# A change to a kernel

A Trainium2 kernel in raw Bass. Each change is traced through the code before it is run; then its result is given, and at the end why.

## The inputs

From the reference program:

~~~python
D_MODEL = 2048
BATCH = 1
SEQ = 256
DEPTH = 1
CHUNK = 64
N_BRANCH = 4
BRANCH_WIDTH = D_MODEL // 2
POOL_WIDTH = BRANCH_WIDTH
POOL_WINDOWS = (2, 4, 8, 16)
POOL_GROUP = POOL_WIDTH // len(POOL_WINDOWS)
SSD_INNER = BRANCH_WIDTH
SSD_HEADDIM = 64
SSD_HEADS = SSD_INNER // SSD_HEADDIM
SSD_STATE = 128
SSD_GROUPS = 4
SSD_HPG = SSD_HEADS // SSD_GROUPS
SSD_CONV = 4
SSD_CONV_DIM = SSD_INNER + 2 * SSD_GROUPS * SSD_STATE
SSD_NORM_GROUPS = SSD_GROUPS
HGRN_KDIM = 128
HGRN_HEADS = BRANCH_WIDTH // HGRN_KDIM
HGRN_VDIM = BRANCH_WIDTH // HGRN_HEADS
HGRN_KEY_WIDTH = HGRN_HEADS * HGRN_KDIM
HGRN_VAL_WIDTH = HGRN_HEADS * HGRN_VDIM
MEM_TOKENS = 256
MEM_HEADS = 4
MEM_WIDTH = BRANCH_WIDTH
MEM_HEAD_DIM = MEM_WIDTH // MEM_HEADS
IN_SPLITS = (POOL_WIDTH, SSD_INNER, SSD_CONV_DIM, SSD_HEADS,
             HGRN_KEY_WIDTH, HGRN_KEY_WIDTH, HGRN_VAL_WIDTH, HGRN_VAL_WIDTH,
             MEM_WIDTH, N_BRANCH * D_MODEL)
IN_COLS = sum(IN_SPLITS)
N_EXPERTS = 64
~~~

The reference program's inputs, by name, type and shape:

~~~text
x: float32 [1, 256, 2048]
mem: float32 [1, 256, 2048]
w_in: float32 [1, 2048, 17424]
conv_w: float32 [1, 4, 2048]
conv_b: float32 [1, 2048]
dt_bias: float32 [1, 16]
a_log: float32 [1, 16]
d_skip: float32 [1, 16]
ssd_norm: float32 [1, 1024]
pool_w: float32 [1, 4, 256, 256]
pool_scale: float32 [1, 1024]
hgrn_lb: float32 [1, 1024]
hgrn_norm: float32 [1, 128]
w_mem_kv: float32 [1, 2048, 2048]
w_branch: float32 [1, 4, 1024, 2048]
w_o: float32 [1, 2048, 2048]
ln1_g: float32 [1, 2048]
ln1_b: float32 [1, 2048]
w_router: float32 [1, 2048, 64]
router_bias: float32 [1, 64]
w_exp_gate: float32 [1, 64, 2048, 256]
w_exp_up: float32 [1, 64, 2048, 256]
w_exp_down: float32 [1, 64, 256, 2048]
w_sh_gate: float32 [1, 2048, 256]
w_sh_up: float32 [1, 2048, 256]
w_sh_down: float32 [1, 256, 2048]
ln2_g: float32 [1, 2048]
ln2_b: float32 [1, 2048]
~~~

## The kernel

This version passes the check below. Parts that the changes do not touch are left out, as marked.

~~~python
import concourse.bass as bass
from concourse import mybir
from concourse.alu_op_type import AluOpType as ALU
f32 = mybir.dt.float32
f32r = mybir.dt.float32r
i32 = mybir.dt.int32
u8 = mybir.dt.uint8
ACT = mybir.ActivationFunctionType
AX = mybir.AxisListType
P = 128
D = 2048
S = 256
TT = S // P
KT = D // P
PARTS = 4
UK, UC = 8, 256
HALVES = 9
QMEM, POOL, FGT, QRY, XS, BC, OGATE, VAL, ZG = range(HALVES)
UP = 2 * HALVES
DBLK = D // UC
UM = 12
N_X = 4
N_KV = 16
# ... lines 24 to 27 left out
N_D0 = N_S0 + 4
N_UNITS = N_D0 + 2
START = 1
RAW, SPLIT = 3, 2
E = 64
TOPK, GROUPS, TOPG = 8, 8, 4
PAIRS = E // 2
CAP = 64
ROUTED_SCALE = 2.5
MASK_SCORE = -1e4
FE = 256
ALPHA = 2.0 ** 0.25
EPS = 1e-5
LEVELS = 9
NP = 28
def build_trunk(nc, units, params, hnorm, wdt, dtb, alog, poolm, poolw, xtok, lnp, wrt, rbias, wgu, wd, out):
    base = 16512
    def at(name, kb, shape, dt=f32):
        return nc.alloc_sbuf_tensor_at(name, shape, dt, offset=base + int(kb * 1024))
# ... lines 47 to 51 left out
    ident = at("ident", 88, [P, P])
    later = at("later", 88.5, [P, P])
    upto = at("upto", 89, [P, P])
    before = at("before", 89.5, [P, P])
# ... lines 56 to 113 left out
    N_CONST = 14
# ... lines 115 to 121 left out
    htok = at("h", 144, [P, TT, D])
    lng = [at("ln1_gain", 96, [P, D]), at("ln2_gain", 64, [P, D])]
    lnb = [at("ln1_bias", 104, [P, D]), at("ln2_bias", 72, [P, D])]
    bns = at("bns", 204, [P, TT, 4, 6])
# ... lines 126 to 137 left out
    EE = [P, TT, E]
# ... lines 139 to 149 left out
    acc = at("acc", 128, [P, TT, D])
    EP = E + 4
    rank = at("rank", 205.5, [P, TT, EP])
    wgt = at("wgt", 206.25, [P, TT, EP])
    slots = at("slots", 94.75, [P, CAP])
    rounds = at("rounds", 207.25, [P, 1], i32)
    rcnt = at("rcnt", 207.3125, [P, 4])
    wgu_t = [at("wgu0", 0, [P, 4, 4, 2 * FE]), at("wgu1", 160, [P, 4, 4, 2 * FE])]
    wd_t = [at("wd0", 112, [P, 2, D]), at("wd1", 96, [P, 2, D])]
    xg = at("xg", 32, [P, KT, 2 * CAP])
    yehi = at("ye_hi", 40, [P, D], f32r)
    yelo = at("ye_lo", 48, [P, D], f32r)
    pick = at("pick", 56, [P, TT, 2, CAP])
    pickw = at("pickw", 57, [P, TT, 2, CAP])
    pickT = at("pickT", 58, [P, TT, P], f32r)
    pickwT = at("pickwT", 62, [P, TT * P])
    wslot = at("wslot", 63, [P, 1])
    eth = at("eth", 59, [P, FE])
    eact = at("eact", 60, [P, FE])
    eactT = at("eactT", 61, [P, 2, P])
    bank = [nc.alloc_psum_tensor(f"bank{b}", [P, 512], f32) for b in range(8)]
    def sem(name):
        return nc.alloc_semaphore(name)
    raw_full = [sem(f"raw_full{s}") for s in range(RAW)]
    hi_done, lo_done, unit_used = sem("hi_done"), sem("lo_done"), sem("unit_used")
# ... lines 175 to 177 left out
    NH = 8
    def cnt(i, per, k):
        return i * per + k
# ... lines 181 to 209 left out
    og = {n: sem("out_" + n) for n in
         "x_in res_ok ln_in stats_ok sd_ok nrm_ok scaled_ok tr_ps hi_ok lo_ok ln_ch w_in whi_ok wlo_ok".split()}
    rt = {n: sem("router_" + n) for n in "ps sum_ok lg_ps exp_ok sel_ok rk_ps ch rounds_ok ready".split()}
    sh = {n: sem("shared_" + n) for n in "th_ok a_ok hi_ok lo_ok acc_ok ch dps".split()}
    ex = {n: sem("expert_" + n) for n in
         "gu_free wslot_ok y_split pick_ok pickw_ok ga_ps xg_act xg_dve gu_ps th_ok a_ok ch at_ps at_ok pt_ps pt_ok y_ps y_ok "
         "sc_ps acc_ok zero round_end out_ok g2".split()}
    gu_full = [sem(f"expert_gu_full{c}") for c in range(4)]
    d_full = [sem(f"expert_d_full{c}") for c in range(2)]
    VC = 35
# ... lines 220 to 225 left out
    def _(sp):
        for u in range(RAW):
            sp.dma_start(raw[u][:, :], units[u]).then_inc(raw_full[u], 16)
        sp.dma_start(wdt_raw[:, :], wdt).then_inc(dt_in, 16)
        sp.dma_start(par[:, :, :], params).then_inc(par_in, 16)
        sp.dma_start(hnw[:, 0:1], hnorm).then_inc(par_in, 16)
        sp.dma_start(dtbias[:, :], dtb).then_inc(par_in, 16)
        sp.dma_start(aneg[:, :], alog).then_inc(par_in, 16)
        with sp.Fori(1, N_UNITS // RAW) as r:
            for u in range(RAW):
                sp.wait_ge(hi_done, r * RAW + (u + 1 - RAW))
                sp.wait_ge(lo_done, r * RAW + (u + 1 - RAW))
                sp.dma_start(raw[u][:, :], units[r * RAW + u]).then_inc(raw_full[u], 16)
        def load_down(pair):
            for c in range(2):
                for j in range(2):
                    sp.dma_start(wd_t[j][:, c, :], wd[pair * 2 + j, c]).then_inc(d_full[c], 16)
        def load_pair(it, pair):
            for c in range(4):
                for j in range(2):
                    sp.wait_ge(ex["gu_free"], it * 4 + (c - 3) + START)
                    sp.dma_start(wgu_t[j][:, c, :, :], wgu[pair * 2 + j, c]).then_inc(gu_full[c], 16)
            sp.wait_ge(ex["y_ps"], it * 4 + START)
            load_down(pair)
        sp.wait_ge(sh["dps"], 8)
        sp.wait_ge(rt["rounds_ok"], 1)
        load_down(0)
        with sp.Fori(1, PAIRS) as pair:
            load_pair(pair, pair)
        n_rounds = sp.value_load(rounds[0:1, 0:1], min_val=1, max_val=4)
        with sp.If(n_rounds > 1):
            with sp.Fori(1, n_rounds) as b:
                with sp.Fori(0, PAIRS) as pair:
                    load_pair(b * PAIRS + pair, pair)
        for t in range(TT):
            for c in range(2):
                sp.wait_ge(og["scaled_ok"], 4 * TT + t * 4 + c * 2 + 2)
                sl = slice(c * 1024, (c + 1) * 1024)
                sp.dma_start(out[t * P:(t + 1) * P, sl], acc[:, t, sl]).then_inc(ex["out_ok"], 16)
        sp.wait_ge(ex["out_ok"], 32 * TT)
    started = [s[n] for n in "cv_ok cx_ps dec_ps dp_ps gs_ok kk_ok o_ps oss_ps p_ok pt_ps sc_ps vh_ok x_ok x_ps y1_ok "
                             "y_ps yh_ok yp_ps ys_ok yss_ps".split()]
# ... lines 268 to 270 left out
    def _(pool):
# ... lines 272 to 321 left out
        for t in range(TT):
            pool.dma_start(htok[:, t, :], xtok[t * P:(t + 1) * P, :]).then_inc(og["x_in"], 16)
        pool.dma_start(wrt_raw[:, :, :], wrt).then_inc(og["w_in"], 16)
        pool.dma_start(lng[0][:, :], lnp[0].partition_broadcast(P)).then_inc(og["ln_in"], 16)
        pool.dma_start(lnb[0][:, :], lnp[1].partition_broadcast(P)).then_inc(og["ln_in"], 16)
        pool.wait_ge(unit_used, N_UNITS - N_X)
        pool.dma_start(lng[1][:, :], lnp[2].partition_broadcast(P)).then_inc(ex["g2"], 16)
        pool.dma_start(lnb[1][:, :], lnp[3].partition_broadcast(P)).then_inc(ex["g2"], 16)
    @block.tensor
    def _(pe):
        pe.wait_ge(lo_done, N_X)
        pe.wait_ge(const_ok, N_CONST)
        pe.wait_ge(dt_w, 2)
# ... lines 335 to 592 left out
        pe.wait_ge(rt["rounds_ok"], 1)
        pe.wait_ge(sh["acc_ok"], 8)
        n_rounds = pe.value_load(rounds[0:1, 0:1], min_val=1, max_val=4)
        with pe.Fori(0, n_rounds) as b:
            def gather(g):
                pe.wait_ge(ex["pick_ok"], b * (PAIRS + 2) + (g + 1))
                for k4 in range(4):
                    pe.wait_ge(ex[("xg_act", "xg_dve")[k4 % 2]], b * (2 * PAIRS + 2) + (g * 2 + k4 // 2) + START)
                    for k in range(4):
                        for t in range(TT):
                            mi = nc.tensor.matmul(bank[k4 % 2][:, k * P:(k + 1) * P],
                                                  htok[:, t, (4 * k4 + k) * P:(4 * k4 + k + 1) * P],
                                                  pick[:, t, :, :].rearrange("p j s -> p (j s)"),
                                                  start=t == 0, stop=t == TT - 1)
                    mi.then_inc(ex["ga_ps"], 1)
            def scatter(i):
                for t in range(TT):
                    for c in range(4):
                        pe.wait_ge(ex["acc_ok"], b * (8 * PAIRS + 8) + i * 8 + max(0, 4 * t + c - 1) + START)
                        for j, y in enumerate((yehi, yelo)):
                            mi = nc.tensor.matmul(bank[6 + c % 2][:, :], pickT[:, t, :], y[:, c * 512:(c + 1) * 512],
                                                  start=j == 0, stop=j == 1)
                        mi.then_inc(ex["sc_ps"], 1)
            gather(0)
            with pe.Fori(0, PAIRS) as pair:
                it = b * PAIRS + pair
                pe.wait_ge(ex["xg_act"], b * (2 * PAIRS + 2) + (pair * 2 + 2) + START)
                pe.wait_ge(ex["xg_dve"], b * (2 * PAIRS + 2) + (pair * 2 + 2) + START)
                pe.wait_ge(ex["a_ok"], it + START)
                for c in range(4):
                    pe.wait_ge(gu_full[c], it * 32 + 32)
                    for k in range(4):
                        for j in range(2):
                            mi = nc.tensor.matmul(bank[3][CAP * j:CAP * j + CAP, :], xg[:, 4 * c + k, CAP * j:CAP * j + CAP],
                                                  wgu_t[j][:, c, k, :], start=c == 0 and k == 0, stop=c == 3 and k == 3)
                    mi.then_inc(ex["gu_free"], 1)
                gather(pair + 1)
                pe.wait_ge(ex["a_ok"], it + 1 + START)
                pe.wait_ge(ex["pt_ok"], it + START)
                for f in range(2):
                    mi = nc.tensor.transpose(bank[2][:, f * P:(f + 1) * P], eact[:, f * P:(f + 1) * P], ident[:, :])
                mi.then_inc(ex["at_ps"], 1)
                pe.wait_ge(ex["zero"], b * 3 + 3)
                pe.wait_ge(ex["y_split"], it * 4 + START)
                scatter(pair)
                pe.wait_ge(ex["pickw_ok"], it + 1)
                pe.wait_ge(ex["at_ok"], it + 1)
                for t in range(TT):
                    mi = nc.tensor.transpose(bank[2][:, S + t * P:S + (t + 1) * P],
                                             pickw[:, t, :, :].rearrange("p j s -> p (j s)"), ident[:, :])
                mi.then_inc(ex["pt_ps"], 1)
                for c in range(4):
                    pe.wait_ge(ex["y_split"], it * 4 + max(0, c - 1) + START)
                    for f in range(2):
                        pe.wait_ge(d_full[f], it * 32 + 32)
                        for j in range(2):
                            mi = nc.tensor.matmul(bank[4 + c % 2][CAP * j:CAP * j + CAP, :], eactT[:, f, CAP * j:CAP * j + CAP],
                                                  wd_t[j][:, f, c * 512:(c + 1) * 512], start=f == 0, stop=f == 1)
                    mi.then_inc(ex["y_ps"], 1)
            pe.wait_ge(ex["y_split"], b * (4 * PAIRS) + 4 * PAIRS + START)
            pe.wait_ge(ex["pt_ok"], b * PAIRS + PAIRS + START)
            scatter(PAIRS)
    @block.scalar
    def _(act):
# ... lines 657 to 663 left out
        def hi(n, u, count):
            act.wait_ge(raw_full[u % RAW], count)
            act.wait_ge(unit_used, n - N_X - SPLIT + 1)
            nc.scalar.activation(whi[u % SPLIT][:, :], raw[u % RAW][:, :], ACT.Copy).then_inc(hi_done, 1)
# ... lines 668 to 806 left out
        def norm_part(k):
            act.wait_ge(og["stats_ok"], k + 1)
            nc.scalar.activation(bnr[:, :, 1:2], bnr[:, :, 0:1], ACT.Sqrt).then_inc(og["sd_ok"], 1)
# ... lines 810 to 812 left out
        for k2 in range(KT // 2):
            act.wait_ge(og["tr_ps"], k2 + 1)
            nc.scalar.activation(hhi[:, 2 * k2:2 * k2 + 2, :], bank[3 + k2 % 4][:, :].rearrange("p (k t) -> p k t", k=2),
                                 ACT.Copy).then_inc(og["hi_ok"], 1)
        for n in (N_S0, N_S0 + 1):
            hi(n, n, (n // RAW + 1) * 16)
        act.wait_ge(rt["ps"], 1)
        nc.scalar.activation(rsum[:, :], bank[7][:, 0:S], ACT.Copy).then_inc(rt["sum_ok"], 1)
        for n in (N_S0 + 2, N_S0 + 3):
            hi(n, n, (n // RAW + 1) * 16)
        act.wait_ge(rt["lg_ps"], 1)
        nc.scalar.activation(score[:, :, :], bank[7][:, S:S + TT * E].rearrange("p (t e) -> p t e", t=TT), ACT.Exp,
                             scale=-1.0).then_inc(rt["exp_ok"], 1)
        hi(N_D0, N_D0, (N_D0 // RAW + 1) * 16)
        act.wait_ge(unit_used, N_D0 - 2 - N_X)
        nc.scalar.activation(sth[:, :], bank[0][:, :], ACT.Tanh, scale=0.5).then_inc(sh["th_ok"], 1)
        hi(N_D0 + 1, N_D0 + 1, ((N_D0 + 1) // RAW + 1) * 16)
        act.wait_ge(sh["a_ok"], 1)
        nc.scalar.activation(shi[:, :, :], sact[:, :].rearrange("p (c t) -> p c t", c=2), ACT.Copy).then_inc(sh["hi_ok"], 1)
        act.wait_ge(rt["rounds_ok"], 1)
        n_rounds = act.value_load(rounds[0:1, 0:1], min_val=1, max_val=4)
        with act.Fori(0, n_rounds) as b:
            def gathered(g, gu):
                act.wait_ge(ex["gu_free"], gu * 4 + START)
                for k4 in (0, 2):
                    act.wait_ge(ex["ga_ps"], b * (4 * PAIRS + 4) + (g * 4 + k4 + 1) + START)
                    nc.scalar.activation(xg[:, 4 * k4:4 * k4 + 4, :], bank[0][:, :].rearrange("p (k s) -> p k s", k=4),
                                         ACT.Copy).then_inc(ex["xg_act"], 1)
            gathered(0, b * PAIRS)
            with act.Fori(0, PAIRS) as pair:
                it = b * PAIRS + pair
                act.wait_ge(ex["gu_free"], it * 4 + 4 + START)
                nc.scalar.activation(eth[:, :], bank[3][:, 0:FE], ACT.Tanh, scale=0.5).then_inc(ex["th_ok"], 1)
                gathered(pair + 1, it + 1)
                act.wait_ge(ex["at_ps"], it + 1 + START)
                act.wait_ge(ex["y_ps"], it * 4 + START)
                nc.scalar.activation(eactT[:, :, :], bank[2][:, 0:S].rearrange("p (f s) -> p f s", f=2), ACT.Copy)\
                    .then_inc(ex["at_ok"], 1)
                act.wait_ge(ex["pt_ps"], it + 1 + START)
                act.wait_ge(ex["y_split"], it * 4 + START)
                nc.scalar.activation(pickwT[:, :], bank[2][:, S:2 * S], ACT.Copy, accum_out=wslot[:, :])\
                    .then_inc(ex["wslot_ok"], 1)
                act.wait_ge(ex["wslot_ok"], it + 1)
                act.wait_ge(ex["sc_ps"], b * (8 * PAIRS + 8) + (pair * 8 + 8))
                for c in range(4):
                    act.wait_ge(ex["y_ps"], it * 4 + (c + 1) + START)
                    nc.scalar.activation(yehi[:, c * 512:(c + 1) * 512], bank[4 + c % 2][:, :], ACT.Copy,
                                         scale=wslot[:, :]).then_inc(ex["y_ok"], 1)
        norm_part(1)
    @block.vector
    def _(dve):
        V = nc.vector
# ... lines 865 to 1126 left out
        def residual(cnt_used, cols, k):
            dve.wait_ge(unit_used, cnt_used)
            hs = htok[:, :, cols]
            V.scalar_tensor_tensor(hs, hs, ALPHA, bank[k % 3][:, :].rearrange("p (t c) -> p t c", t=TT), ALU.mult,
                                   ALU.add).then_inc(og["res_ok"], 1)
# ... lines 1132 to 1140 left out
        def lstep(ins):
            lch[0] += 1
            ins.then_inc(rt["ch"], 1)
            dve.wait_ge(rt["ch"], lch[0])
        def chunk_stats(src, c):
            for t in range(TT):
                lstep(V.bn_stats(bns[:, t, c, :], src[:, t, c * 512:(c + 1) * 512]))
        def norm_stats(k):
            for t in range(TT):
                lstep(V.bn_aggr(bna[:, t, :], bns[:, t, :, :]))
            V.tensor_scalar(bnr[:, :, 0:1], bna[:, :, 1:2], EPS, None, ALU.add).then_inc(og["stats_ok"], 1)
            dve.wait_ge(og["sd_ok"], k + 1)
            lstep(V.reciprocal(bnr[:, :, 2:3], bnr[:, :, 1:2]))
        def norm_scale(k, t, sl):
            v = (htok, acc)[k][:, t, sl]
            lstep(V.scalar_tensor_tensor(v, v, bna[:, t, 0:1], lng[k][:, sl], ALU.subtract, ALU.mult))
            V.scalar_tensor_tensor(v, v, bnr[:, t, 2:3], lnb[k][:, sl], ALU.mult, ALU.add).then_inc(og["scaled_ok"], 1)
        dve.wait_ge(og["res_ok"], 6 + START)
        for c in range(3):
            chunk_stats(htok, c)
# ... lines 1161 to 1167 left out
        chunk_stats(htok, 3)
        norm_stats(0)
        dve.wait_ge(og["ln_in"], 32)
        def h_low(k2):
            dve.wait_ge(og["hi_ok"], k2 + 1)
            sl = slice(2 * k2, 2 * k2 + 2)
            V.tensor_tensor(hlo[:, sl, :], bank[3 + k2 % 4][:, :].rearrange("p (k t) -> p k t", k=2),
                            hhi[:, sl, :].bitcast(f32), ALU.subtract).then_inc(og["lo_ok"], 1)
# ... lines 1176 to 1199 left out
        V.scalar_tensor_tensor(sact[:, :], sact[:, :], 0.5, bank[1][:, :], ALU.mult, ALU.mult).then_inc(sh["a_ok"], 1)
# ... lines 1201 to 1223 left out
        def acc_start(chunks):
            for i in chunks:
                j, t, cc = i // 4, i // 2 % 2, i % 2
                dve.wait_ge(sh["dps"], i + 1)
                sl = slice(j * 1024 + cc * 512, j * 1024 + (cc + 1) * 512)
                V.scalar_tensor_tensor(acc[:, t, sl], htok[:, t, sl], ALPHA, bank[2 + i % 5][:, :], ALU.mult, ALU.add)\
                    .then_inc(sh["acc_ok"], 1)
# ... lines 1231 to 1251 left out
        dve.wait_ge(rt["rounds_ok"], 1)
        dve.wait_ge(unit_used, N_UNITS - N_X)
        n_rounds = dve.value_load(rounds[0:1, 0:1], min_val=1, max_val=4)
        with dve.Fori(0, n_rounds) as b:
            PK = PAIRS + 2
            def choose(g):
                r = rank[:, :, bass.ds(g * 2, 2)].unsqueeze(3).broadcast_to([P, TT, 2, CAP])
                sl = slots[:, :].unsqueeze(1).unsqueeze(1).broadcast_to([P, TT, 2, CAP])
                V.tensor_tensor(pick[:, :, :, :], sl, r, ALU.is_equal).then_inc(ex["pick_ok"], 1)
            def gathered(g, used):
                dve.wait_ge(ex["gu_free"], used * 4 + START)
                for k4 in (1, 3):
                    dve.wait_ge(ex["ga_ps"], b * (4 * PAIRS + 4) + (g * 4 + k4 + 1) + START)
                    V.tensor_copy(xg[:, 4 * k4:4 * k4 + 4, :], bank[1][:, :].rearrange("p (k s) -> p k s", k=4))\
                        .then_inc(ex["xg_dve"], 1)
            def add_out(i):
                for t in range(TT):
                    for c in range(4):
                        dve.wait_ge(ex["sc_ps"], b * (8 * PAIRS + 8) + (i * 8 + 4 * t + c + 1))
                        a = acc[:, t, c * 512:(c + 1) * 512]
                        V.tensor_tensor(a, a, bank[6 + c % 2][:, :], ALU.add).then_inc(ex["acc_ok"], 1)
            dve.wait_ge(ex["ga_ps"], b * (4 * PAIRS + 4) + START)
            choose(0)
            gathered(0, b * PAIRS)
            choose(1)
            V.memset(yehi[:, :].bitcast(f32), 0.0).then_inc(ex["zero"], 1)
            V.memset(yelo[:, :].bitcast(f32), 0.0).then_inc(ex["zero"], 1)
            V.memset(pickT[:, :, :].bitcast(f32), 0.0).then_inc(ex["zero"], 1)
            with dve.Fori(0, PAIRS) as pair:
                it = b * PAIRS + pair
                dve.wait_ge(ex["th_ok"], it + 1)
                dve.wait_ge(ex["at_ps"], it + START)
                V.scalar_tensor_tensor(eact[:, :], eth[:, :], 1.0, bank[3][:, 0:FE], ALU.add, ALU.mult).then_inc(ex["ch"], 1)
                dve.wait_ge(ex["ch"], it + 1)
                V.scalar_tensor_tensor(eact[:, :], eact[:, :], 0.5, bank[3][:, FE:2 * FE], ALU.mult, ALU.mult)\
                    .then_inc(ex["a_ok"], 1)
                dve.wait_ge(ex["pt_ps"], it + START)
                r = rank[:, :, bass.ds(pair * 2, 2)].unsqueeze(3).broadcast_to([P, TT, 2, CAP])
                sl = slots[:, :].unsqueeze(1).unsqueeze(1).broadcast_to([P, TT, 2, CAP])
                V.tensor_tensor(pickw[:, :, :, :], sl, r, ALU.is_equal).then_inc(ex["round_end"], 1)
                dve.wait_ge(ex["round_end"], b * (PAIRS + 1) + (pair + 1))
                V.tensor_tensor(pickw[:, :, :, :], pickw[:, :, :, :],
                                wgt[:, :, bass.ds(pair * 2, 2)].unsqueeze(3).broadcast_to([P, TT, 2, CAP]), ALU.mult)\
                    .then_inc(ex["pickw_ok"], 1)
                gathered(pair + 1, it + 1)
                choose(pair + 2)
                dve.wait_ge(ex["acc_ok"], b * (8 * PAIRS + 8) + pair * 8 + START)
                add_out(pair)
                dve.wait_ge(ex["wslot_ok"], it + 1)
                V.tensor_scalar(pickT[:, :, :], bank[2][:, S:2 * S].rearrange("p (t s) -> p t s", t=TT), 0.0, None,
                                ALU.is_gt).then_inc(ex["pt_ok"], 1)
                for c in range(4):
                    dve.wait_ge(ex["y_ok"], it * 4 + (c + 1) + START)
                    sl = slice(c * 512, (c + 1) * 512)
                    V.scalar_tensor_tensor(yelo[:, sl], bank[4 + c % 2][:, :], wslot[:, :], yehi[:, sl].bitcast(f32),
                                           ALU.mult, ALU.subtract).then_inc(ex["y_split"], 1)
            dve.wait_ge(ex["acc_ok"], b * (8 * PAIRS + 8) + 8 * PAIRS + START)
            add_out(PAIRS)
            dve.wait_ge(ex["pick_ok"], b * PK + PK)
            dve.wait_ge(ex["pickw_ok"], b * PAIRS + PAIRS)
            dve.wait_ge(ex["sc_ps"], b * (8 * PAIRS + 8) + (8 * PAIRS + 8))
            V.tensor_scalar(rank[:, :, :], rank[:, :, :], float(CAP), None, ALU.subtract).then_inc(ex["round_end"], 1)
            dve.wait_ge(ex["round_end"], b * (PAIRS + 1) + (PAIRS + 1))
            dve.wait_ge(ex["acc_ok"], b * (8 * PAIRS + 8) + (8 * PAIRS + 8) + START)
        dve.wait_ge(ex["g2"], 32)
        for c in range(4):
            chunk_stats(acc, c)
# ... lines 1319 to 1323 left out
def _unit(w):
    return w.reshape(UK, P, UC).transpose(1, 0, 2).reshape(P, UK * UC)
def _columns(w):
    return [_unit(w[k:k + UK * P]) for k in range(0, w.shape[0], UK * P)]
def kernel(**inputs):
# ... lines 1329 to 1333 left out
    W = PARTS * UC
# ... lines 1335 to 1377 left out
    arrays = {
# ... lines 1379 to 1382 left out
        "dtb": np.broadcast_to(np.tile(v["dt_bias"][0], TT), (P, TT * 16)),
        "alog": np.broadcast_to(np.tile(v["a_log"][0], TT), (P, TT * 16)),
# ... lines 1385 to 1395 left out
    handles = [nc.dram_tensor(k, a.shape, mybir.dt.from_np(a.dtype), kind="ExternalInput").ap() for k, a in arrays.items()]
    out = nc.dram_tensor("out", (S, D), f32, kind="ExternalOutput").ap()
# ... lines 1398 to 1401 left out
~~~

## The check

Each version is built for the chip and then run in the instruction-level simulator with its race detector on. The run must end, and the outputs must be finite and agree with the reference within bounds. A version can fail by a data race, a semaphore race, a deadlock, NaN or inf, wrong values, a read of memory that it has not written, or a refusal by the build. The simulator fills memory that was never written with NaN and refuses most reads of bytes that still belong to an earlier tile.

## Change 1, to the kernel above

~~~diff
--- before.py
+++ after.py
@@ -40,6 +40,8 @@
 EPS = 1e-5
 LEVELS = 9
 NP = 28
+QUADS = PAIRS // 2
+Q4 = 4 * CAP
 def build_trunk(nc, units, params, hnorm, wdt, dtb, alog, poolm, poolw, xtok, lnp, wrt, rbias, wgu, wd, out):
     base = 16512
     def at(name, kb, shape, dt=f32):
@@ -120,8 +122,8 @@
     macc = at("macc", 200, [P, 2 * S])
     mtmp = at("mtmp", 202, [P, 2 * S])
     htok = at("h", 144, [P, TT, D])
-    lng = [at("ln1_gain", 96, [P, D]), at("ln2_gain", 64, [P, D])]
-    lnb = [at("ln1_bias", 104, [P, D]), at("ln2_bias", 72, [P, D])]
+    lng = [at("ln1_gain", 96, [P, D]), at("ln2_gain", 0, [P, D])]
+    lnb = [at("ln1_bias", 104, [P, D]), at("ln2_bias", 8, [P, D])]
     bns = at("bns", 204, [P, TT, 4, 6])
     bna = at("bna", 204.25, [P, TT, 2])
     bnr = at("bnr", 204.5, [P, TT, 4])
@@ -147,8 +149,10 @@
     wsum = at("wsum", 111.5, [P, TT, 2])
     rbias_t = at("router_bias", 95.25, [P, E])
     glt = at("group_before", 95, [P, GROUPS, GROUPS])
-    acc = at("acc", 128, [P, TT, D])
-    EP = E + 4
+    acc = [at("acc0", 32, [P, D]), at("acc1", 192, [P, D])]
+    tok_hi = at("h_tok_hi", 128, [P, TT, D], f32r)
+    tok_lo = at("h_tok_lo", 144, [P, TT, D], f32r)
+    EP = E + 8
     rank = at("rank", 205.5, [P, TT, EP])
     wgt = at("wgt", 206.25, [P, TT, EP])
     slots = at("slots", 94.75, [P, CAP])
@@ -156,17 +160,17 @@
     rcnt = at("rcnt", 207.3125, [P, 4])
     wgu_t = [at("wgu0", 0, [P, 4, 4, 2 * FE]), at("wgu1", 160, [P, 4, 4, 2 * FE])]
     wd_t = [at("wd0", 112, [P, 2, D]), at("wd1", 96, [P, 2, D])]
-    xg = at("xg", 32, [P, KT, 2 * CAP])
-    yehi = at("ye_hi", 40, [P, D], f32r)
-    yelo = at("ye_lo", 48, [P, D], f32r)
-    pick = at("pick", 56, [P, TT, 2, CAP])
-    pickw = at("pickw", 57, [P, TT, 2, CAP])
-    pickT = at("pickT", 58, [P, TT, P], f32r)
-    pickwT = at("pickwT", 62, [P, TT * P])
-    wslot = at("wslot", 63, [P, 1])
-    eth = at("eth", 59, [P, FE])
-    eact = at("eact", 60, [P, FE])
-    eactT = at("eactT", 61, [P, 2, P])
+    xg = [at(f"xg{j}", 40 + 16 * j, [P, KT, Q4]) for j in range(2)]
+    yehi = at("ye_hi", 72, [P, D], f32r)
+    yelo = at("ye_lo", 80, [P, D], f32r)
+    pick = at("pick", 200, [P, TT, 4, CAP], f32r)
+    pickw = at("pickw", 202, [P, TT, 2, CAP])
+    pickT = at("pickT", 203, [P, TT, P], f32r)
+    eth = at("eth", 90.5, [P, FE])
+    eact = at("eact", 91.5, [P, FE])
+    eactT = at("eactT", 92.5, [P, 2, P])
+    pickwT = at("pickwT", 93.5, [P, TT * P])
+    wslot = at("wslot", 207.5, [P, 1])
     bank = [nc.alloc_psum_tensor(f"bank{b}", [P, 512], f32) for b in range(8)]
     def sem(name):
         return nc.alloc_semaphore(name)
@@ -210,6 +214,7 @@
     og = {n: sem("out_" + n) for n in
          "x_in res_ok ln_in stats_ok sd_ok nrm_ok scaled_ok tr_ps hi_ok lo_ok ln_ch w_in whi_ok wlo_ok".split()}
     rt = {n: sem("router_" + n) for n in "ps sum_ok lg_ps exp_ok sel_ok rk_ps ch rounds_ok ready".split()}
+    tk = {n: sem("tokens_" + n) for n in "alpha_ok hi_ok lo_ok".split()}
     sh = {n: sem("shared_" + n) for n in "th_ok a_ok hi_ok lo_ok acc_ok ch dps".split()}
     ex = {n: sem("expert_" + n) for n in
          "gu_free wslot_ok y_split pick_ok pickw_ok ga_ps xg_act xg_dve gu_ps th_ok a_ok ch at_ps at_ok pt_ps pt_ok y_ps y_ok "
@@ -257,11 +262,14 @@
             with sp.Fori(1, n_rounds) as b:
                 with sp.Fori(0, PAIRS) as pair:
                     load_pair(b * PAIRS + pair, pair)
+        sp.wait_ge(ex["gu_free"], n_rounds * (4 * PAIRS) + (START - 2))
+        sp.dma_start(lng[1][:, :], lnp[2].partition_broadcast(P)).then_inc(ex["g2"], 16)
+        sp.dma_start(lnb[1][:, :], lnp[3].partition_broadcast(P)).then_inc(ex["g2"], 16)
         for t in range(TT):
             for c in range(2):
                 sp.wait_ge(og["scaled_ok"], 4 * TT + t * 4 + c * 2 + 2)
                 sl = slice(c * 1024, (c + 1) * 1024)
-                sp.dma_start(out[t * P:(t + 1) * P, sl], acc[:, t, sl]).then_inc(ex["out_ok"], 16)
+                sp.dma_start(out[t * P:(t + 1) * P, sl], acc[t][:, sl]).then_inc(ex["out_ok"], 16)
         sp.wait_ge(ex["out_ok"], 32 * TT)
     started = [s[n] for n in "cv_ok cx_ps dec_ps dp_ps gs_ok kk_ok o_ps oss_ps p_ok pt_ps sc_ps vh_ok x_ok x_ps y1_ok "
                              "y_ps yh_ok yp_ps ys_ok yss_ps".split()]
@@ -324,9 +332,11 @@
         pool.dma_start(wrt_raw[:, :, :], wrt).then_inc(og["w_in"], 16)
         pool.dma_start(lng[0][:, :], lnp[0].partition_broadcast(P)).then_inc(og["ln_in"], 16)
         pool.dma_start(lnb[0][:, :], lnp[1].partition_broadcast(P)).then_inc(og["ln_in"], 16)
-        pool.wait_ge(unit_used, N_UNITS - N_X)
-        pool.dma_start(lng[1][:, :], lnp[2].partition_broadcast(P)).then_inc(ex["g2"], 16)
-        pool.dma_start(lnb[1][:, :], lnp[3].partition_broadcast(P)).then_inc(ex["g2"], 16)
+        for t in range(TT):
+            pool.wait_ge(tk["alpha_ok"], TT)
+            pool.wait_ge(tk["hi_ok"], t + 1)
+            nc.gpsimd.tensor_tensor(tok_lo[:, t, :], htok[:, t, :], tok_hi[:, t, :].bitcast(f32), ALU.subtract)\
+                .then_inc(tk["lo_ok"], 1)
     @block.tensor
     def _(pe):
         pe.wait_ge(lo_done, N_X)
@@ -594,64 +604,79 @@
         pe.wait_ge(sh["acc_ok"], 8)
         n_rounds = pe.value_load(rounds[0:1, 0:1], min_val=1, max_val=4)
         with pe.Fori(0, n_rounds) as b:
-            def gather(g):
-                pe.wait_ge(ex["pick_ok"], b * (PAIRS + 2) + (g + 1))
-                for k4 in range(4):
-                    pe.wait_ge(ex[("xg_act", "xg_dve")[k4 % 2]], b * (2 * PAIRS + 2) + (g * 2 + k4 // 2) + START)
-                    for k in range(4):
-                        for t in range(TT):
-                            mi = nc.tensor.matmul(bank[k4 % 2][:, k * P:(k + 1) * P],
-                                                  htok[:, t, (4 * k4 + k) * P:(4 * k4 + k + 1) * P],
-                                                  pick[:, t, :, :].rearrange("p j s -> p (j s)"),
-                                                  start=t == 0, stop=t == TT - 1)
-                    mi.then_inc(ex["ga_ps"], 1)
-            def scatter(i):
-                for t in range(TT):
+            pe.wait_ge(tk["lo_ok"], TT)
+            def gather_block(i, j, before):
+                pe.wait_ge(ex[("xg_act", "xg_dve")[j % 2]], b * (2 * PAIRS + 4) + before + START)
+                for k in range(2):
+                    o = bank[j % 2][:, k * Q4:(k + 1) * Q4]
+                    sl = slice((2 * i + k) * P, (2 * i + k + 1) * P)
+                    for t in range(TT):
+                        for x, h in enumerate((tok_hi, tok_lo)):
+                            mi = nc.tensor.matmul(o, h[:, t, sl], pick[:, t, :, :].rearrange("p j s -> p (j s)"),
+                                                  start=t == 0 and x == 0, stop=t == TT - 1 and x == 1)
+                mi.then_inc(ex["ga_ps"], 1)
+            def scatter(i, chunks):
+                for j in chunks:
+                    t, c = j // 4, j % 4
+                    pe.wait_ge(ex["acc_ok"], b * (8 * PAIRS + 8) + i * 8 + max(0, j - 1) + START)
+                    for x, y in enumerate((yehi, yelo)):
+                        mi = nc.tensor.matmul(bank[6 + c % 2][:, :], pickT[:, t, :], y[:, c * 512:(c + 1) * 512],
+                                              start=x == 0, stop=x == 1)
+                    mi.then_inc(ex["sc_ps"], 1)
+            pe.wait_ge(ex["pick_ok"], b * (QUADS + 2) + 1)
+            for j in range(8):
+                gather_block(j, j, j // 2)
+            with pe.Fori(0, PAIRS // 4) as four:
+                for u in range(4):
+                    pair = four * 4 + u
+                    it = b * PAIRS + pair
+                    buf, half = xg[u // 2], u % 2
+                    if half == 0:
+                        pe.wait_ge(ex["xg_act"], b * (2 * PAIRS + 4) + (pair * 2 + 4) + START)
+                        pe.wait_ge(ex["xg_dve"], b * (2 * PAIRS + 4) + (pair * 2 + 4) + START)
+                        pe.wait_ge(ex["pick_ok"], b * (QUADS + 2) + (four * 2 + (u // 2 + 2)))
+                    pe.wait_ge(ex["a_ok"], it + START)
                     for c in range(4):
-                        pe.wait_ge(ex["acc_ok"], b * (8 * PAIRS + 8) + i * 8 + max(0, 4 * t + c - 1) + START)
-                        for j, y in enumerate((yehi, yelo)):
-                            mi = nc.tensor.matmul(bank[6 + c % 2][:, :], pickT[:, t, :], y[:, c * 512:(c + 1) * 512],
-                                                  start=j == 0, stop=j == 1)
-                        mi.then_inc(ex["sc_ps"], 1)
-            gather(0)
-            with pe.Fori(0, PAIRS) as pair:
-                it = b * PAIRS + pair
-                pe.wait_ge(ex["xg_act"], b * (2 * PAIRS + 2) + (pair * 2 + 2) + START)
-                pe.wait_ge(ex["xg_dve"], b * (2 * PAIRS + 2) + (pair * 2 + 2) + START)
-                pe.wait_ge(ex["a_ok"], it + START)
-                for c in range(4):
-                    pe.wait_ge(gu_full[c], it * 32 + 32)
-                    for k in range(4):
-                        for j in range(2):
-                            mi = nc.tensor.matmul(bank[3][CAP * j:CAP * j + CAP, :], xg[:, 4 * c + k, CAP * j:CAP * j + CAP],
-                                                  wgu_t[j][:, c, k, :], start=c == 0 and k == 0, stop=c == 3 and k == 3)
-                    mi.then_inc(ex["gu_free"], 1)
-                gather(pair + 1)
-                pe.wait_ge(ex["a_ok"], it + 1 + START)
-                pe.wait_ge(ex["pt_ok"], it + START)
-                for f in range(2):
-                    mi = nc.tensor.transpose(bank[2][:, f * P:(f + 1) * P], eact[:, f * P:(f + 1) * P], ident[:, :])
-                mi.then_inc(ex["at_ps"], 1)
-                pe.wait_ge(ex["zero"], b * 3 + 3)
-                pe.wait_ge(ex["y_split"], it * 4 + START)
-                scatter(pair)
-                pe.wait_ge(ex["pickw_ok"], it + 1)
-                pe.wait_ge(ex["at_ok"], it + 1)
-                for t in range(TT):
-                    mi = nc.tensor.transpose(bank[2][:, S + t * P:S + (t + 1) * P],
-                                             pickw[:, t, :, :].rearrange("p j s -> p (j s)"), ident[:, :])
-                mi.then_inc(ex["pt_ps"], 1)
-                for c in range(4):
-                    pe.wait_ge(ex["y_split"], it * 4 + max(0, c - 1) + START)
+                        pe.wait_ge(gu_full[c], it * 32 + 32)
+                        for k in range(4):
+                            for j in range(2):
+                                mi = nc.tensor.matmul(bank[3][CAP * j:CAP * j + CAP, :],
+                                                      buf[:, 4 * c + k, CAP * (2 * half + j):CAP * (2 * half + j + 1)],
+                                                      wgu_t[j][:, c, k, :], start=c == 0 and k == 0, stop=c == 3 and k == 3)
+                        mi.then_inc(ex["gu_free"], 1)
+                    pe.wait_ge(ex["zero"], b * 3 + 3)
+                    pe.wait_ge(ex["y_split"], it * 4 + START)
+                    pe.wait_ge(ex["pt_ok"], it + START)
+                    for j in range(3):
+                        gather_block(4 * half + j, j, pair * 2 + (4 + j // 2))
+                        scatter(pair, (2 * j, 2 * j + 1))
+                    pe.wait_ge(ex["a_ok"], it + 1 + START)
                     for f in range(2):
-                        pe.wait_ge(d_full[f], it * 32 + 32)
-                        for j in range(2):
-                            mi = nc.tensor.matmul(bank[4 + c % 2][CAP * j:CAP * j + CAP, :], eactT[:, f, CAP * j:CAP * j + CAP],
-                                                  wd_t[j][:, f, c * 512:(c + 1) * 512], start=f == 0, stop=f == 1)
-                    mi.then_inc(ex["y_ps"], 1)
+                        mi = nc.tensor.transpose(bank[2][:, f * P:(f + 1) * P], eact[:, f * P:(f + 1) * P], ident[:, :])
+                    mi.then_inc(ex["at_ps"], 1)
+                    pe.wait_ge(ex["pickw_ok"], b * (PAIRS + 1) + (pair + 1))
+                    for t in range(TT):
+                        mi = nc.tensor.transpose(bank[2][:, S + t * P:S + (t + 1) * P],
+                                                 pickw[:, t, :, :].rearrange("p j s -> p (j s)"), ident[:, :])
+                    mi.then_inc(ex["pt_ps"], 1)
+                    gather_block(4 * half + 3, 3, pair * 2 + 5)
+                    scatter(pair, (6, 7))
+                    pe.wait_ge(ex["at_ok"], it + 1)
+                    for c in range(4):
+                        if c == 2:
+                            pe.wait_ge(ex["xg_act"], b * (2 * PAIRS + 4) + (pair * 2 + 6) + START)
+                        if c == 3:
+                            pe.wait_ge(ex["xg_dve"], b * (2 * PAIRS + 4) + (pair * 2 + 6) + START)
+                        for f in range(2):
+                            pe.wait_ge(d_full[f], it * 32 + 32)
+                            for j in range(2):
+                                mi = nc.tensor.matmul(bank[(4, 5, 0, 1)[c]][CAP * j:CAP * j + CAP, :],
+                                                      eactT[:, f, CAP * j:CAP * j + CAP],
+                                                      wd_t[j][:, f, c * 512:(c + 1) * 512], start=f == 0, stop=f == 1)
+                        mi.then_inc(ex["y_ps"], 1)
             pe.wait_ge(ex["y_split"], b * (4 * PAIRS) + 4 * PAIRS + START)
             pe.wait_ge(ex["pt_ok"], b * PAIRS + PAIRS + START)
-            scatter(PAIRS)
+            scatter(PAIRS, range(8))
     @block.scalar
     def _(act):
         for n in range(N_X):
@@ -818,6 +843,8 @@
             hi(n, n, (n // RAW + 1) * 16)
         act.wait_ge(rt["ps"], 1)
         nc.scalar.activation(rsum[:, :], bank[7][:, 0:S], ACT.Copy).then_inc(rt["sum_ok"], 1)
+        act.wait_ge(og["scaled_ok"], 4 * TT)
+        nc.scalar.activation(acc[1][:, :], htok[:, 1, :], ACT.Copy, scale=ALPHA).then_inc(tk["alpha_ok"], 1)
         for n in (N_S0 + 2, N_S0 + 3):
             hi(n, n, (n // RAW + 1) * 16)
         act.wait_ge(rt["lg_ps"], 1)
@@ -826,38 +853,46 @@
         hi(N_D0, N_D0, (N_D0 // RAW + 1) * 16)
         act.wait_ge(unit_used, N_D0 - 2 - N_X)
         nc.scalar.activation(sth[:, :], bank[0][:, :], ACT.Tanh, scale=0.5).then_inc(sh["th_ok"], 1)
+        act.wait_ge(lo_done, N_D0)
+        nc.scalar.activation(acc[0][:, :], htok[:, 0, :], ACT.Copy, scale=ALPHA).then_inc(tk["alpha_ok"], 1)
         hi(N_D0 + 1, N_D0 + 1, ((N_D0 + 1) // RAW + 1) * 16)
         act.wait_ge(sh["a_ok"], 1)
         nc.scalar.activation(shi[:, :, :], sact[:, :].rearrange("p (c t) -> p c t", c=2), ACT.Copy).then_inc(sh["hi_ok"], 1)
+        act.wait_ge(unit_used, N_D0 - N_X)
+        for t in range(TT):
+            nc.scalar.activation(tok_hi[:, t, :], htok[:, t, :], ACT.Copy).then_inc(tk["hi_ok"], 1)
         act.wait_ge(rt["rounds_ok"], 1)
         n_rounds = act.value_load(rounds[0:1, 0:1], min_val=1, max_val=4)
         with act.Fori(0, n_rounds) as b:
-            def gathered(g, gu):
-                act.wait_ge(ex["gu_free"], gu * 4 + START)
-                for k4 in (0, 2):
-                    act.wait_ge(ex["ga_ps"], b * (4 * PAIRS + 4) + (g * 4 + k4 + 1) + START)
-                    nc.scalar.activation(xg[:, 4 * k4:4 * k4 + 4, :], bank[0][:, :].rearrange("p (k s) -> p k s", k=4),
-                                         ACT.Copy).then_inc(ex["xg_act"], 1)
-            gathered(0, b * PAIRS)
-            with act.Fori(0, PAIRS) as pair:
-                it = b * PAIRS + pair
-                act.wait_ge(ex["gu_free"], it * 4 + 4 + START)
-                nc.scalar.activation(eth[:, :], bank[3][:, 0:FE], ACT.Tanh, scale=0.5).then_inc(ex["th_ok"], 1)
-                gathered(pair + 1, it + 1)
-                act.wait_ge(ex["at_ps"], it + 1 + START)
-                act.wait_ge(ex["y_ps"], it * 4 + START)
-                nc.scalar.activation(eactT[:, :, :], bank[2][:, 0:S].rearrange("p (f s) -> p f s", f=2), ACT.Copy)\
-                    .then_inc(ex["at_ok"], 1)
-                act.wait_ge(ex["pt_ps"], it + 1 + START)
-                act.wait_ge(ex["y_split"], it * 4 + START)
-                nc.scalar.activation(pickwT[:, :], bank[2][:, S:2 * S], ACT.Copy, accum_out=wslot[:, :])\
-                    .then_inc(ex["wslot_ok"], 1)
-                act.wait_ge(ex["wslot_ok"], it + 1)
-                act.wait_ge(ex["sc_ps"], b * (8 * PAIRS + 8) + (pair * 8 + 8))
-                for c in range(4):
-                    act.wait_ge(ex["y_ps"], it * 4 + (c + 1) + START)
-                    nc.scalar.activation(yehi[:, c * 512:(c + 1) * 512], bank[4 + c % 2][:, :], ACT.Copy,
-                                         scale=wslot[:, :]).then_inc(ex["y_ok"], 1)
+            def gathered(buf, i, before):
+                act.wait_ge(ex["ga_ps"], b * (4 * PAIRS + 8) + before + 1 + START)
+                nc.scalar.activation(xg[buf][:, 2 * i:2 * i + 2, :], bank[0][:, :].rearrange("p (k s) -> p k s", k=2),
+                                     ACT.Copy).then_inc(ex["xg_act"], 1)
+            for j in range(0, 8, 2):
+                gathered(0, j, j)
+            with act.Fori(0, PAIRS // 4) as four:
+                for u in range(4):
+                    pair = four * 4 + u
+                    it = b * PAIRS + pair
+                    buf, half = 1 - u // 2, u % 2
+                    act.wait_ge(ex["gu_free"], it * 4 + 4 + START)
+                    nc.scalar.activation(eth[:, :], bank[3][:, 0:FE], ACT.Tanh, scale=0.5).then_inc(ex["th_ok"], 1)
+                    for j in (0, 2):
+                        gathered(buf, 4 * half + j, pair * 4 + (8 + j))
+                    act.wait_ge(ex["at_ps"], it + 1 + START)
+                    act.wait_ge(ex["y_ps"], it * 4 + START)
+                    nc.scalar.activation(eactT[:, :, :], bank[2][:, 0:S].rearrange("p (f s) -> p f s", f=2), ACT.Copy)\
+                        .then_inc(ex["at_ok"], 1)
+                    act.wait_ge(ex["pt_ps"], it + 1 + START)
+                    act.wait_ge(ex["y_split"], it * 4 + START)
+                    nc.scalar.activation(pickwT[:, :], bank[2][:, S:2 * S], ACT.Copy, accum_out=wslot[:, :])\
+                        .then_inc(ex["wslot_ok"], 1)
+                    act.wait_ge(ex["wslot_ok"], it + 1)
+                    act.wait_ge(ex["sc_ps"], b * (8 * PAIRS + 8) + (pair * 8 + 8))
+                    for c in range(4):
+                        act.wait_ge(ex["y_ps"], it * 4 + (c + 1) + START)
+                        nc.scalar.activation(yehi[:, c * 512:(c + 1) * 512], bank[(4, 5, 0, 1)[c]][:, :], ACT.Copy,
+                                             scale=wslot[:, :]).then_inc(ex["y_ok"], 1)
         norm_part(1)
     @block.vector
     def _(dve):
@@ -1144,7 +1179,7 @@
             dve.wait_ge(rt["ch"], lch[0])
         def chunk_stats(src, c):
             for t in range(TT):
-                lstep(V.bn_stats(bns[:, t, c, :], src[:, t, c * 512:(c + 1) * 512]))
+                lstep(V.bn_stats(bns[:, t, c, :], src[t][:, c * 512:(c + 1) * 512]))
         def norm_stats(k):
             for t in range(TT):
                 lstep(V.bn_aggr(bna[:, t, :], bns[:, t, :, :]))
@@ -1152,12 +1187,12 @@
             dve.wait_ge(og["sd_ok"], k + 1)
             lstep(V.reciprocal(bnr[:, :, 2:3], bnr[:, :, 1:2]))
         def norm_scale(k, t, sl):
-            v = (htok, acc)[k][:, t, sl]
+            v = (htok[:, t, :], acc[t])[k][:, sl]
             lstep(V.scalar_tensor_tensor(v, v, bna[:, t, 0:1], lng[k][:, sl], ALU.subtract, ALU.mult))
             V.scalar_tensor_tensor(v, v, bnr[:, t, 2:3], lnb[k][:, sl], ALU.mult, ALU.add).then_inc(og["scaled_ok"], 1)
         dve.wait_ge(og["res_ok"], 6 + START)
         for c in range(3):
-            chunk_stats(htok, c)
+            chunk_stats([htok[:, t, :] for t in range(TT)], c)
         dve.wait_ge(og["whi_ok"], 1)
         V.tensor_tensor(wrt_st[:, :, E:2 * E], wrt_raw[:, :, :], wrt_st[:, :, 0:E].bitcast(f32), ALU.subtract)\
             .then_inc(og["wlo_ok"], 1)
@@ -1165,7 +1200,7 @@
         for k in range(6, 8):
             residual(N_O0 + 2 * k + 2 - N_X, slice(k * UC, (k + 1) * UC), k)
         dve.wait_ge(og["res_ok"], DBLK + START)
-        chunk_stats(htok, 3)
+        chunk_stats([htok[:, t, :] for t in range(TT)], 3)
         norm_stats(0)
         dve.wait_ge(og["ln_in"], 32)
         def h_low(k2):
@@ -1226,8 +1261,8 @@
                 j, t, cc = i // 4, i // 2 % 2, i % 2
                 dve.wait_ge(sh["dps"], i + 1)
                 sl = slice(j * 1024 + cc * 512, j * 1024 + (cc + 1) * 512)
-                V.scalar_tensor_tensor(acc[:, t, sl], htok[:, t, sl], ALPHA, bank[2 + i % 5][:, :], ALU.mult, ALU.add)\
-                    .then_inc(sh["acc_ok"], 1)
+                dve.wait_ge(tk["alpha_ok"], TT)
+                V.tensor_tensor(acc[t][:, sl], acc[t][:, sl], bank[2 + i % 5][:, :], ALU.add).then_inc(sh["acc_ok"], 1)
         dve.wait_ge(rt["ps"], 1)
         acc_start(range(4))
         dve.wait_ge(rt["sel_ok"], 1)
@@ -1253,65 +1288,72 @@
         dve.wait_ge(unit_used, N_UNITS - N_X)
         n_rounds = dve.value_load(rounds[0:1, 0:1], min_val=1, max_val=4)
         with dve.Fori(0, n_rounds) as b:
-            PK = PAIRS + 2
             def choose(g):
+                r = rank[:, :, bass.ds(g * 4, 4)].unsqueeze(3).broadcast_to([P, TT, 4, CAP])
+                sl = slots[:, :].unsqueeze(1).unsqueeze(1).broadcast_to([P, TT, 4, CAP])
+                V.tensor_tensor(pick[:, :, :, :], sl, r, ALU.is_equal).then_inc(ex["pick_ok"], 1)
+            def weigh(g):
                 r = rank[:, :, bass.ds(g * 2, 2)].unsqueeze(3).broadcast_to([P, TT, 2, CAP])
+                w = wgt[:, :, bass.ds(g * 2, 2)].unsqueeze(3).broadcast_to([P, TT, 2, CAP])
                 sl = slots[:, :].unsqueeze(1).unsqueeze(1).broadcast_to([P, TT, 2, CAP])
-                V.tensor_tensor(pick[:, :, :, :], sl, r, ALU.is_equal).then_inc(ex["pick_ok"], 1)
-            def gathered(g, used):
-                dve.wait_ge(ex["gu_free"], used * 4 + START)
-                for k4 in (1, 3):
-                    dve.wait_ge(ex["ga_ps"], b * (4 * PAIRS + 4) + (g * 4 + k4 + 1) + START)
-                    V.tensor_copy(xg[:, 4 * k4:4 * k4 + 4, :], bank[1][:, :].rearrange("p (k s) -> p k s", k=4))\
-                        .then_inc(ex["xg_dve"], 1)
-            def add_out(i):
-                for t in range(TT):
-                    for c in range(4):
-                        dve.wait_ge(ex["sc_ps"], b * (8 * PAIRS + 8) + (i * 8 + 4 * t + c + 1))
-                        a = acc[:, t, c * 512:(c + 1) * 512]
-                        V.tensor_tensor(a, a, bank[6 + c % 2][:, :], ALU.add).then_inc(ex["acc_ok"], 1)
-            dve.wait_ge(ex["ga_ps"], b * (4 * PAIRS + 4) + START)
+                V.tensor_tensor(pickw[:, :, :, :], sl, r, ALU.is_equal).then_inc(ex["round_end"], 1)
+                dve.wait_ge(ex["round_end"], b * (PAIRS + 2) + (g + 1))
+                V.tensor_tensor(pickw[:, :, :, :], pickw[:, :, :, :], w, ALU.mult).then_inc(ex["pickw_ok"], 1)
+            def gathered(buf, i, before):
+                dve.wait_ge(ex["ga_ps"], b * (4 * PAIRS + 8) + before + 1 + START)
+                V.tensor_copy(xg[buf][:, 2 * i:2 * i + 2, :], bank[1][:, :].rearrange("p (k s) -> p k s", k=2))\
+                    .then_inc(ex["xg_dve"], 1)
+            def add_out(i, chunks):
+                for j in chunks:
+                    t, c = j // 4, j % 4
+                    dve.wait_ge(ex["sc_ps"], b * (8 * PAIRS + 8) + (i * 8 + j + 1))
+                    a = acc[t][:, c * 512:(c + 1) * 512]
+                    V.tensor_tensor(a, a, bank[6 + c % 2][:, :], ALU.add).then_inc(ex["acc_ok"], 1)
+            dve.wait_ge(ex["ga_ps"], b * (4 * PAIRS + 8) + START)
             choose(0)
-            gathered(0, b * PAIRS)
-            choose(1)
+            dve.wait_ge(ex["pt_ps"], b * PAIRS + START)
+            weigh(0)
             V.memset(yehi[:, :].bitcast(f32), 0.0).then_inc(ex["zero"], 1)
             V.memset(yelo[:, :].bitcast(f32), 0.0).then_inc(ex["zero"], 1)
             V.memset(pickT[:, :, :].bitcast(f32), 0.0).then_inc(ex["zero"], 1)
-            with dve.Fori(0, PAIRS) as pair:
-                it = b * PAIRS + pair
-                dve.wait_ge(ex["th_ok"], it + 1)
-                dve.wait_ge(ex["at_ps"], it + START)
-                V.scalar_tensor_tensor(eact[:, :], eth[:, :], 1.0, bank[3][:, 0:FE], ALU.add, ALU.mult).then_inc(ex["ch"], 1)
-                dve.wait_ge(ex["ch"], it + 1)
-                V.scalar_tensor_tensor(eact[:, :], eact[:, :], 0.5, bank[3][:, FE:2 * FE], ALU.mult, ALU.mult)\
-                    .then_inc(ex["a_ok"], 1)
-                dve.wait_ge(ex["pt_ps"], it + START)
-                r = rank[:, :, bass.ds(pair * 2, 2)].unsqueeze(3).broadcast_to([P, TT, 2, CAP])
-                sl = slots[:, :].unsqueeze(1).unsqueeze(1).broadcast_to([P, TT, 2, CAP])
-                V.tensor_tensor(pickw[:, :, :, :], sl, r, ALU.is_equal).then_inc(ex["round_end"], 1)
-                dve.wait_ge(ex["round_end"], b * (PAIRS + 1) + (pair + 1))
-                V.tensor_tensor(pickw[:, :, :, :], pickw[:, :, :, :],
-                                wgt[:, :, bass.ds(pair * 2, 2)].unsqueeze(3).broadcast_to([P, TT, 2, CAP]), ALU.mult)\
-                    .then_inc(ex["pickw_ok"], 1)
-                gathered(pair + 1, it + 1)
-                choose(pair + 2)
-                dve.wait_ge(ex["acc_ok"], b * (8 * PAIRS + 8) + pair * 8 + START)
-                add_out(pair)
-                dve.wait_ge(ex["wslot_ok"], it + 1)
-                V.tensor_scalar(pickT[:, :, :], bank[2][:, S:2 * S].rearrange("p (t s) -> p t s", t=TT), 0.0, None,
-                                ALU.is_gt).then_inc(ex["pt_ok"], 1)
-                for c in range(4):
-                    dve.wait_ge(ex["y_ok"], it * 4 + (c + 1) + START)
-                    sl = slice(c * 512, (c + 1) * 512)
-                    V.scalar_tensor_tensor(yelo[:, sl], bank[4 + c % 2][:, :], wslot[:, :], yehi[:, sl].bitcast(f32),
-                                           ALU.mult, ALU.subtract).then_inc(ex["y_split"], 1)
+            for j in range(1, 8, 2):
+                gathered(0, j, j)
+            choose(1)
+            with dve.Fori(0, PAIRS // 4) as four:
+                for u in range(4):
+                    pair = four * 4 + u
+                    it = b * PAIRS + pair
+                    buf, half = 1 - u // 2, u % 2
+                    dve.wait_ge(ex["th_ok"], it + 1)
+                    dve.wait_ge(ex["at_ps"], it + START)
+                    V.scalar_tensor_tensor(eact[:, :], eth[:, :], 1.0, bank[3][:, 0:FE], ALU.add, ALU.mult)\
+                        .then_inc(ex["ch"], 1)
+                    dve.wait_ge(ex["ch"], it + 1)
+                    V.scalar_tensor_tensor(eact[:, :], eact[:, :], 0.5, bank[3][:, FE:2 * FE], ALU.mult, ALU.mult)\
+                        .then_inc(ex["a_ok"], 1)
+                    dve.wait_ge(ex["acc_ok"], b * (8 * PAIRS + 8) + pair * 8 + START)
+                    add_out(pair, (0, 1))
+                    gathered(buf, 4 * half + 1, pair * 4 + 9)
+                    add_out(pair, (2, 3, 4, 5))
+                    gathered(buf, 4 * half + 3, pair * 4 + 11)
+                    add_out(pair, (6, 7))
+                    dve.wait_ge(ex["wslot_ok"], it + 1)
+                    V.tensor_scalar(pickT[:, :, :], bank[2][:, S:2 * S].rearrange("p (t s) -> p t s", t=TT), 0.0, None,
+                                    ALU.is_gt).then_inc(ex["pt_ok"], 1)
+                    for c in range(4):
+                        dve.wait_ge(ex["y_ok"], it * 4 + (c + 1) + START)
+                        sl = slice(c * 512, (c + 1) * 512)
+                        V.scalar_tensor_tensor(yelo[:, sl], bank[(4, 5, 0, 1)[c]][:, :], wslot[:, :],
+                                               yehi[:, sl].bitcast(f32), ALU.mult, ALU.subtract).then_inc(ex["y_split"], 1)
+                    weigh(pair + 1)
+                    if half == 1:
+                        choose(four * 2 + (u // 2 + 2))
             dve.wait_ge(ex["acc_ok"], b * (8 * PAIRS + 8) + 8 * PAIRS + START)
-            add_out(PAIRS)
-            dve.wait_ge(ex["pick_ok"], b * PK + PK)
-            dve.wait_ge(ex["pickw_ok"], b * PAIRS + PAIRS)
-            dve.wait_ge(ex["sc_ps"], b * (8 * PAIRS + 8) + (8 * PAIRS + 8))
+            add_out(PAIRS, range(8))
+            dve.wait_ge(ex["pick_ok"], b * (QUADS + 2) + (QUADS + 2))
+            dve.wait_ge(ex["pickw_ok"], b * (PAIRS + 1) + (PAIRS + 1))
             V.tensor_scalar(rank[:, :, :], rank[:, :, :], float(CAP), None, ALU.subtract).then_inc(ex["round_end"], 1)
-            dve.wait_ge(ex["round_end"], b * (PAIRS + 1) + (PAIRS + 1))
+            dve.wait_ge(ex["round_end"], b * (PAIRS + 2) + (PAIRS + 2))
             dve.wait_ge(ex["acc_ok"], b * (8 * PAIRS + 8) + (8 * PAIRS + 8) + START)
         dve.wait_ge(ex["g2"], 32)
         for c in range(4):
~~~

### Trace

1. The diff, hunk by hunk.
 - Constants: `QUADS` = 16, `Q4` = 256.
 - `lng[1]`/`lnb[1]` move to KB 0 and 8.
 - `acc` splits into KB 32 and 192; `tok_hi` is at 128, `tok_lo` at 144 (where `htok` is); `EP` becomes 72.
 - Expert buffers: two `xg` at 40 and 56, `yehi` 72, `yelo` 80, `pick` 200, `pickw` 202, `pickT` 203, `eth`/`eact`/`eactT`/`pickwT` 90.5 to 94.5, `wslot` 207.5.
 - Semaphores `tk`.
 - SP: gain and bias loads, stores from `acc[t]`.
 - Pool: `tok_lo`.
 - PE: `gather_block` (banks 0, 1), `scatter` (6, 7), reordered pair body, y banks (4, 5, 0, 1).
 - ACT: alpha copies, `tok_hi`, new `gathered`.
 - DVE: accessors, `acc_start`, `choose`, `weigh`, `gathered`, `add_out`, pair body.

2. Do the moved buffers overlap? In KB: wgu0 0–32, acc0 32–40, xg0 40–56, xg1 56–72, yehi 72–80, yelo 80–88, constants 88–90, eth to 91.5, eact to 92.5, eactT to 93.5, pickwT to 94.5, slots 94.75–95, wd1 96–112, wd0 112–128, tok_hi 128–144, tok_lo 144–160, wgu1 160–192, acc1 192–200, pick 200–202, pickw 202–203, pickT 203–204. `rank` takes 2·72·4 = 576 bytes from 205.5, ending at 206.0625; `wgt` ends at 206.8125; `wslot` ends at 207.5 KB plus 4 bytes. The base is 16512, so the last byte is near 228996, under 229376. No overlap among the printed names; older tenants are in lines left out.

3. Can SP load `lng[1]` while `wgu0` is in use? Total pairs N = 32·n_rounds; the wait is 4N + START − 2. After chunk c of the last pair, `gu_free` is START + 4(N−1) + c + 1, so c = 1 meets it. Chunks 0 and 1 of `wgu0` are KB 0–16, exactly the two targets. This closes.

4. Who has finished with `htok` when Pool overwrites it as `tok_lo`? Pool waits `alpha_ok` = 2 and `hi_ok` = t+1. ACT's alpha copies follow its eight `tr_ps` waits and `scaled_ok` = 8, so transposes and normalization are over. `acc_start` no longer reads `htok`. PE waits `lo_ok` = 2 before gathering. Pool's operands are all SBUF, which it may access. Closed.

5. Does ACT's `act.wait_ge(lo_done, N_D0)` form a cycle? It precedes `hi(N_D0 + 1)`, and the low parts up to N_D0−1 depend on high parts already issued above it. The low-part code is left out, so only this much is established.

6. Gather counts. `ga_ps` per round is 8 + 4·32 = 136, matching `4 * PAIRS + 8`. Each evacuator makes 4 + 2·32 = 68, matching `2 * PAIRS + 4`. Pair 0, block 0: PE waits 4 + START, the four prologue evacuations of bank 0. Pair 17, block 3: 39 + START on `xg_dve`, being 4 + 34 + 1. Pair 31: ACT's second wait is at 31·4 + 10 + 1 = 135, DVE's at 136. All agree.

7. Is `pick` overwritten too early? `choose(q+2)` runs at `half == 1`, after `gathered(..., pair * 4 + 11)` has seen block 7 of the next quad. Choices number 2 + 16 = 18 = QUADS + 2. The last slice is rank columns 68–71, inside EP = 72. `weigh(32)` reads wgt columns 64–65; the padding's writer is in lines left out.

8. Is `xg` overwritten in use? Quad q uses `xg[q % 2]`, while quad q+1 fills the other. ACT waits `gu_free` past the current pair; DVE waits `th_ok`, which follows that. PE finished quad q−1 earlier in its program order. Closed.

9. Scatter and adders. For j = 2 PE needs `acc_ok` +1; for j = 4, +3, reachable because block 1 is issued before DVE's `gathered` at index 9. For j = 7, +6: adds 0–5 precede DVE's wait for block 3, which PE issues before scatter 6. No cycle for the first, a middle or the last pair.

10. Banks 0 and 1 now hold y chunks 2 and 3. PE waits `xg_act` and `xg_dve` at pair·2 + 6 before them, and the next pair's gather follows `pe.wait_ge(ex["y_split"], it * 4 + START)`, which covers both readers. Clean.

11. Bank 2 carries two transposes: eact in columns 0–255, pickw in 256–511. The removed PE code had `pe.wait_ge(ex["pickw_ok"], it + 1)` and `pe.wait_ge(ex["at_ok"], it + 1)` before the pickw transposes. The new code increments `at_ps`, waits only `pickw_ok`, then transposes into `bank[2][:, S + t * P:...]`. `pe.wait_ge(ex["at_ok"], it + 1)` now stands after `scatter(pair, (6, 7))`.

12. Is ACT's read of bank 2 ordered against that write by something else? ACT waits `at_ps` and `y_ps`, then reads `bank[2][:, 0:S]` into `eactT`, incrementing `at_ok`. Pair 0: PE raises `at_ps` to 1 + START. `pickw_ok` is already 1 from `weigh(0)` before the loop, so PE goes straight on to write columns 256–511 while the same increment releases ACT's read. A middle pair, 17, needs `pickw_ok` 18, supplied by `weigh(17)` at the end of pair 16, again no barrier. Pair 31 is the same. No ACT event lies between on PE; ACT's `pt_ps` wait comes after its read.

13. Do disjoint columns excuse it? Both accesses cover all 128 partitions of bank 2. The Trainium skill's PSUM page says a TensorE write and a ScalarE read on one bank and quadrant collide even at disjoint columns, raising `PSUM_COLLISION`; it says to guard by bank and quadrant, not by address. So this is an unordered bank conflict.

14. The other bank 2 edges hold: the next eact transpose follows `pt_ok`, after DVE's read, which follows ACT's `wslot_ok`. `weigh` follows `wslot_ok`, so pickw's transposes are over. `round_end` is 33 + 1 = PAIRS + 2.

15. Weighing: the counts and buffer hand-offs close, and unseen padding or older tenants cannot carry a verdict. The bank 2 conflict occurs from the first pair and no wait prevents it. The forecast is a report of unordered accesses to that bank by PE and ACT, unless the detector compares byte ranges alone.

Verdict before the run: it fails with a data race (chance of passing: 20 in 100).

### Result

The version failed with a data race.

~~~text
PsumBankConflict: PSUM bank conflict (core 0): Activation READ(bank2) and the earlier PE WRITE(bank2) both use PSUM bank 2, partitions 0-31, and nothing orders them: the earlier instruction is PE instruction #10483 and engine Activation is only synchronized with PE instructions through #10481.
Prior Instruction I-4948 :  PE Matmult out=[dt.float32@bank2_set+384:[[512, 128], [1, 128]]] in=[dt.float32@ident_58_set:[[128, 128], [1, 128]], dt.float32@pickw_181_set+128:[[256, 128], [1, 128]]] start_tensor_calc=True stop_tensor_calc=True is_transpose=True tile_size=(128, 128) tile_position=(0, 0)  update:S[expert_pt_ps]++1
Current Instruction I-6238 : ACT Activation wait:S[expert_y_ps]>=R[Activation_tmp_6235] out=[dt.float32@eactT_185_set:[[256, 128], [1, 256]]] in=[dt.float32@bank2_set:[[512, 128], [1, 256]], 0, 1, 0] func=ActivationFunctionType.Copy  update:S[expert_at_ok]++1
~~~

## Why change 1 failed

Another version passed the same check. Against the failing version:

~~~diff
--- before.py
+++ after.py
@@ -262,7 +262,7 @@
             with sp.Fori(1, n_rounds) as b:
                 with sp.Fori(0, PAIRS) as pair:
                     load_pair(b * PAIRS + pair, pair)
-        sp.wait_ge(ex["gu_free"], n_rounds * (4 * PAIRS) + (START - 2))
+        sp.wait_ge(ex["gu_free"], n_rounds * (4 * PAIRS) + START)
         sp.dma_start(lng[1][:, :], lnp[2].partition_broadcast(P)).then_inc(ex["g2"], 16)
         sp.dma_start(lnb[1][:, :], lnp[3].partition_broadcast(P)).then_inc(ex["g2"], 16)
         for t in range(TT):
@@ -654,14 +654,14 @@
                     for f in range(2):
                         mi = nc.tensor.transpose(bank[2][:, f * P:(f + 1) * P], eact[:, f * P:(f + 1) * P], ident[:, :])
                     mi.then_inc(ex["at_ps"], 1)
+                    gather_block(4 * half + 3, 3, pair * 2 + 5)
+                    scatter(pair, (6, 7))
+                    pe.wait_ge(ex["at_ok"], it + 1)
                     pe.wait_ge(ex["pickw_ok"], b * (PAIRS + 1) + (pair + 1))
                     for t in range(TT):
                         mi = nc.tensor.transpose(bank[2][:, S + t * P:S + (t + 1) * P],
                                                  pickw[:, t, :, :].rearrange("p j s -> p (j s)"), ident[:, :])
                     mi.then_inc(ex["pt_ps"], 1)
-                    gather_block(4 * half + 3, 3, pair * 2 + 5)
-                    scatter(pair, (6, 7))
-                    pe.wait_ge(ex["at_ok"], it + 1)
                     for c in range(4):
                         if c == 2:
                             pe.wait_ge(ex["xg_act"], b * (2 * PAIRS + 4) + (pair * 2 + 6) + START)
~~~

In the failing version PE transposes `eact` into columns 0–255 of bank 2 and increments `at_ps`. It then waits only for `pickw_ok` before writing the `pickw` transposes to columns 256–511. For pair 0 that value comes from `weigh(0)` before the loop, and later from `weigh(pair + 1)` one pair earlier, so it says nothing about ACT's read in this pair. The same `at_ps` increment releases ACT's read of `bank[2][:, 0:S]` into `eactT`. ACT's `y_ps` wait covers only the previous pair, and the `at_ok` wait stands after `scatter(pair, (6, 7))`, too late.

The message names this pair: the PE write at `bank2_set+384` (S + P, the second `pickw` transpose) and ACT's `eactT` read. ACT is synchronized through #10481, the write is #10483.

In the first kernel `pe.wait_ge(ex["at_ok"], it + 1)` stood directly before these transposes. The repair puts gather block 3, scatter 6–7 and that `at_ok` wait ahead of them, so ACT's read has completed. This is a cure, since `at_ok` is incremented by the read itself.

The rule is in both message and skill page: two engines on one PSUM bank and quadrant must be ordered, even at disjoint columns. By the Trainium skill's PSUM page, an overlap on a chip raises `PSUM_COLLISION` and mostly corrupts reads; not run here.

The trace in hindsight. Steps 11 to 13 decided it: the moved `at_ok` wait, the early `pickw_ok`, and the bank × quadrant rule; the message names that pair.

Step 2 is false in "No overlap among the printed names": `pick` (200–202) lies on `macc`, `pickw` and `pickT` (202–204) on `mtmp`, and `wd1` (96–112) on `ln1_gain`, `ln1_bias` and `wsum` (111.5). The passing version keeps these placements.

The result settles step 15's doubt, "unless the detector compares byte ranges alone": the flagged ranges are columns 0–255 and 384–511. Steps 2, 5 and 7 left older tenants, low-part code and padding to unseen lines; the passing version raised no failure there. No second fault was named. The repair also raises SP's `gu_free` wait from `START - 2` to `START`; that line does not touch bank 2, and because the passing version changes it, that run does not test the weaker wait that step 3 closed by counting.

To carry over. When work is reordered around a PSUM bank whose halves serve two purposes, check that each TensorE write still waits for the other engine's read of the bank, including reads of the other columns; the ready semaphore of the write's own input does not give that order when, like `pickw_ok` here, it is raised without waiting for that read.
